# A change to a kernel

A Trainium2 kernel in raw Bass. Each change is traced through the code before it is run; then its result is given, and at the end why.

## The inputs

From the reference program:

~~~python
D_MODEL = 1024
BATCH = 1
SEQ = 512
DEPTH = 1
CONV_WIDTH = D_MODEL
CONV_K = 3
HEAD_DIM = 64
N_Q_HEADS = 8
N_KV_HEADS = 2
GQA_GROUP = N_Q_HEADS // N_KV_HEADS
WINDOW = 128
BLOCK = WINDOW
ROPE_THETA = 10000.0
Q_WIDTH = N_Q_HEADS * HEAD_DIM
KV_WIDTH = N_KV_HEADS * HEAD_DIM
D_FF = 2816
FFN_CONV_K = 3
EPS = 1e-5
IN_SIZES = (CONV_WIDTH, CONV_WIDTH, CONV_WIDTH, Q_WIDTH, KV_WIDTH, KV_WIDTH, D_MODEL, D_MODEL)
IN_WIDTH = sum(IN_SIZES)
IN_SPLITS = tuple(int(c) for c in np.cumsum(IN_SIZES)[:-1])
N_SB_HEADS = 8
N_FOX_HEADS = 8
SB_WIDTH = N_SB_HEADS * HEAD_DIM
FOX_WIDTH = N_FOX_HEADS * HEAD_DIM
MIX_WIDTH = SB_WIDTH + FOX_WIDTH
IN_WIDTH_2 = 3 * SB_WIDTH + 3 * FOX_WIDTH + N_FOX_HEADS
BLOCK_Q = 128
N_MOD = 9
EPS_2 = 1e-6
_drawn_inputs = setup_inputs
def setup_inputs(seed=0):
    out = dict(first_inputs(seed))
    for name, value in second_inputs(seed + 1).items():
        if name != "x":
            out[name + "_2"] = value
    return out
def setup_inputs(seed=0):
    import zlib
    import numpy as np
    out = dict(_drawn_inputs(seed))
    spreads = {}
    factors = {'b_attn_out': 4.341,
     'sinks': 5.548,
     'norm_ffn_w': 3.777,
     'ffn_conv_b': 5.4,
     'b_mod_2': 3.639,
     'g_ffn1_2': 6.342,
     'g_mix_2': 4.565,
     'g_q_2': 8.0,
     'g_k_2': 8.0,
     'g_ffn2_2': 7.942}
    for name, (base, spread) in spreads.items():
        noise = np.random.default_rng([zlib.crc32(name.encode()), seed]).standard_normal(out[name].shape)
        drawn = base * np.exp(spread * noise) if base else spread * noise
        out[name] = jnp.asarray(drawn.astype(out[name].dtype))
    for name, factor in factors.items():
        out[name] = (out[name] * factor).astype(out[name].dtype)
    return out
~~~

## The kernel

This version passes the check below. Parts that the changes do not touch are left out, as marked.

~~~python
from contextlib import ExitStack
import numpy as np
import concourse.bass as bass
from concourse import mybir
from concourse.alu_op_type import AluOpType as ALU
ACT = mybir.ActivationFunctionType
F32 = mybir.dt.float32
F32R = mybir.dt.float32r
I32 = mybir.dt.int32
AX_X = mybir.AxisListType.X
P = 128
SEQ = 512
TB = SEQ // P
D_MODEL = 1024
KC = D_MODEL // P
HEAD_DIM = 64
D_FF = 2816
FF_TILES = D_FF // P
FF_PARTS = (8, 8, 6)
N_SWA_HEADS = 8
IN1 = dict(cb=0, cc=1024, cx=2048, q=3072, k=3584, v=3712, gc=3840, ga=4864)
IN2 = dict(sq=0, sk=512, sv=1024, fq=1536, fk=2048, fv=2560, ff=3072)
N_FOX = 8
N_MOD = 9
MOD_TILES = N_MOD * KC
MOD_CHUNKS = N_MOD * KC
MOD_RING = 5
MOD_GROUPS = ((0, 20), (20, 36), (36, 56), (56, 72))
MOD_BANKS = [(t1 - t0) // 4 for t0, t1 in MOD_GROUPS]
EPS1 = 1e-5
EPS2 = 1e-6
MASKED = -1e30
ROPE_THETA = 10000.0
TWO_PI = 6.283185307179586
PI_A = 6.28125
PI_B = float(np.float32(TWO_PI - PI_A))
ROUND = 12582912.0
# ... lines 38 to 47 left out
N_STEPS = 8
N_SB = 4
HEAD_ORDER = (0, 1, 2, 3, 6, 4, 5, 7)
OPEN_STRIPS = 3
AUX = 7
LATE_BANK = ATT_BANKS[(N_STEPS - 1) % 2][1]
O_BANK = 7
W_N = 2 * P
# ... lines 56 to 85 left out
def ffn_units(name, a, a0, b, b0, down):
    t0 = 0
    for part, tiles in enumerate(FF_PARTS):
        stage_units((name, "up", part), [s for t in range(t0, t0 + tiles) for s in ((a, a0 + t * P, 0, KC), (b, b0 + t * P, 0, KC))])
        stage_units((name, "down", part), [(down, t * P, t0, tiles) for t in range(KC)])
# ... lines 91 to 95 left out
stage_units("w_o", [("w_o_2", t * P, 0, KC) for t in range(KC)])
ffn_units(2, "w2_gate_2", 0, "w2_up_2", 0, "w2_down_2")
N_UNITS = len(UNITS)
MOD_AT = {}
for _u in range(U["mix_out"] + 2, U[0, "down", 2]):
    _m = sum(map(len, MOD_AT.values()))
# ... lines 102 to 107 stand in the diff
    for _p in range(3):
        Y_FILL[_f, _p] = 16 + _f * FF_TILES + sum(FF_PARTS[:_p])
def constants():
    c = np.zeros((P, N_CONST), np.float32)
    p, f = np.arange(P)[:, None], np.arange(P)[None, :]
    half = HEAD_DIM // 2
    c[:, C_IDENT:C_IDENT + P] = p == f
    c[:, C_ROT:C_ROT + P] = np.where(f % HEAD_DIM < half, -1.0 * (p == f + half), 1.0 * (p == f - half))
# ... lines 116 to 124 left out
    c[:, C_FREQ] = np.float32(ROPE_THETA) ** (-(2.0 * (np.arange(P) % half)).astype(np.float32) / HEAD_DIM)
# ... lines 126 to 132 left out
def f32(t):
    return t.bitcast(F32)
def two_blocks(nc, d, out):
    ctx = ExitStack()
    with ctx:
        def sb(name, shape, dt=F32, stack=ctx):
            return stack.enter_context(nc.sbuf_tensor(name, shape, dt))
        def sem(name):
            return ctx.enter_context(nc.semaphore(name))
# ... lines 142 to 152 left out
        ones = sb("ones", [P, P])
# ... lines 154 to 159 left out
        sink_c = sb("sink_c", [P, N_SWA_HEADS])
        bf_c = sb("bf_c", [P, N_FOX])
        mod = sb("mod", [P, MOD_TILES])
        gains = sb("gains", [P, 6 * KC])
        c_act = sb("c_act", [P, KC])
        ssum = sb("ssum", [P, SEQ])
# ... lines 166 to 171 stand in the diff
        u_hi = sb("u_hi", [P, KC, SEQ], F32R)
        u_lo = sb("u_lo", [P, KC, SEQ], F32R)
        with ExitStack() as r1:
            heads = sb("heads", [P, 6, SEQ], F32, r1)
            fq, fk, nf = (sb(n, [P, SEQ], F32, r1) for n in ("fq", "fk", "nf"))
            f_wide = sb("f_wide", [P, TB, P], F32, r1)
            gate = sb("gate", [P, 3 * TB * N_FOX], F32, r1)
        with ExitStack() as r1:
            x_norm = sb("x_norm", [P, TB, D_MODEL], F32, r1)
# ... lines 181 to 184 left out
        with ExitStack() as r2:
            x_in = sb("x_in", [P, TB, D_MODEL], F32, r2)
            vec_rows = sb("vec_rows", [P, 3, P], F32, r2)
        with ExitStack() as r2:
            mod_raw = [sb(f"mod_raw{n}", [P, D_MODEL], F32, r2) for n in range(MOD_RING)]
# ... lines 190 to 218 left out
        ps = ctx.enter_context(nc.psum_tensor("ps", [P, 8, SEQ], F32))
# ... lines 220 to 222 left out
        HEADS = [slice(HEAD_DIM * n, HEAD_DIM * (n + 1)) for n in range(2)]
        raw_in = [sem(f"raw_in{n}") for n in range(SLOTS)]
        hi_cut, lo_cut, unit_done = sem("hi_cut"), sem("lo_cut"), sem("unit_done")
        bank_read = [sem(f"bank_read{n}") for n in range(2)]
        first_in, const_in, pos_landed, row_landed = (sem(n) for n in ("first_in", "const_in", "pos_landed", "row_landed"))
        x_landed = [sem(f"x_landed{tb}") for tb in range(TB)]
        vec_landed = [sem(f"vec_landed{t}") for t in range(len(VEC_TILES))]
        x_turned, x_set, vec_turned, vec_set = (sem(n) for n in ("x_turned", "x_set", "vec_turned", "vec_set"))
        warm_set, row_root, row_scaled, half_turned, half_hi, half_lo = (
            sem(n) for n in ("warm_set", "row_root", "row_scaled", "half_turned", "half_hi", "half_lo"))
        pool_set, const_set, tables_set = sem("pool_set"), sem("const_set"), sem("tables_set")
        angle_set, silu_c_set = sem("angle_set"), sem("silu_c_set")
# ... lines 235 to 240 stand in the diff
        rotated, roped, v_turned, v_set, k_copied, kv_set = (
            sem(n) for n in ("rotated", "roped", "v_turned", "v_set", "k_copied", "kv_set"))
        q_hi_set, q_lo_set, v_hi_set, v_lo_set = (sem(n) for n in ("q_hi_set", "q_lo_set", "v_hi_set", "v_lo_set"))
        w_scored, w_peak, w_exped, w_prob, w_turned, w_valued, w_out = (
            sem(n) for n in ("w_scored", "w_peak", "w_exped", "w_prob", "w_turned", "w_valued", "w_out"))
        p_hi_set, p_lo_set = sem("p_hi_set"), sem("p_lo_set")
        o_hi_set, o_lo_set, gated, g_set, ga_set, at_set = (
            sem(n) for n in ("o_hi_set", "o_lo_set", "gated", "g_set", "ga_set", "at_set"))
        mod_in = [sem(f"mod_in{n}") for n in range(MOD_RING)]
        mod_taken, mod_turned, mod_summed, mod_set = (sem(n) for n in ("mod_taken", "mod_turned", "mod_summed", "mod_set"))
        f_set, f_turned, f_sum, f_log, f_exp, fc_summed, fc_set, fc_turned, nf_set, aux_set = (
            sem(n) for n in ("f_set", "f_turned", "f_sum", "f_log", "f_exp", "fc_summed", "fc_set", "fc_turned", "nf_set", "aux_set"))
        proj_v, pv_turned = sem("proj_v"), sem("pv_turned")
        st_q_hi, st_q_lo, st_v_hi = (sem(n) for n in ("st_q_hi", "st_q_lo", "st_v_hi"))
        at_scored, at_valued, at_out, p_cut, pt_hi = (sem(n) for n in ("at_scored", "at_valued", "at_out", "p_cut", "pt_hi"))
        sb_soft, sb_kept, sb_masked, sb_later, sb_exped = (sem(n) for n in ("sb_soft", "sb_kept", "sb_masked", "sb_later", "sb_exped"))
        head_sq, head_total, head_root, head_normed = (sem(n) for n in ("head_sq", "head_total", "head_root", "head_normed"))
        fx_peak, fx_exped, fx_prob, fx_turned = (sem(n) for n in ("fx_peak", "fx_exped", "fx_prob", "fx_turned"))
        out_turned, out_copied, out_written = sem("out_turned"), sem("out_copied"), sem("out_written")
        def vcol(name, k=0):
            return vec[:, VEC[name] + k:VEC[name] + k + 1]
        def bank(b):
            return ps[:, b, :]
        def ubank(u):
            return ps[:, {U["w_o"] + 2: 3, U["w_o"] + 3: LATE_BANK}.get(u, u % 2), :]
# ... lines 266 to 269 left out
        def tri(banks, j):
            return ps[:, banks[TRI_BANK[j]], TRI_COL[j]:TRI_COL[j] + TRI_N[j]]
        def packed(banks):
            return [(banks[b], at, n) for b, at, n in PACKED]
        EPS_COL = {EPS1: small[:, 0:1], EPS2: small[:, 1:2], EPS1 * EPS2: small[:, 2:3]}
        plain_r = t_a[0][:, 2:2 + SEQ]
# ... lines 276 to 278 left out
        w_mod = d["w_mod_2"][0]
        out_tok = out[0].rearrange("(t p) n -> p t n", p=P)
        GAIN = {"mix": lambda c: vcol("norm_mix_w", c), "ffn0": lambda c: vcol("norm_ffn_w", c)}
        SHIFT = {"mix": None, "ffn0": None}
        for _s, _name in enumerate(("ffn1", "mix2", "ffn2")):
# ... lines 284 to 289 stand in the diff
        def half_bank(h, c):
            return ps[:, 2 + (h * KC + c) % TURN_BANKS, 0:HALF]
        def win_pieces(n):
            return (2 + 2 * (n % 2), 0, 512), (3 + 2 * (n % 2), 512, 384)
        def factor(s, c):
            return gains[:, (3 + s) * KC + c:(3 + s) * KC + c + 1]
        def load_vec(e, t):
            for name, n in VEC_TILES[t]:
                r = VEC[name] - t * P
                src = d[name]
                axes = "abcd"[:len(src.shape)]
                flat = src.rearrange(" ".join(axes) + " -> (" + " ".join(axes) + ")") if len(axes) > 1 else src
                e.dma_start(vec_rows[r:r + n, t, :], flat.rearrange("(r p) -> r p", p=P)).then_inc(vec_landed[t], 16)
        def sync(e):
# ... lines 304 to 322 left out
            for u in range(SLOTS, N_UNITS):
                e.wait_ge(unit_done, u - SLOTS + 1)
                load_strip(u)
                for m in MOD_AT.get(u - 1, ()):
                    k, s0 = m % KC, (m // KC) * D_MODEL
# ... lines 328 to 331 left out
                    e.dma_start(mod_raw[m % MOD_RING][:, :], w_mod[k * P:(k + 1) * P, s0:s0 + D_MODEL]).then_inc(mod_in[m % MOD_RING], 16)
        def scalar(e):
            own = [0]
            def after_own(ins):
                ins.then_inc(act_own, 1)
                own[0] += 1
                e.wait_ge(act_own, own[0])
            cut = [0]
            def cut_hi(u):
                if u >= N_UNITS or u < cut[0]:
                    return
                assert u == cut[0]
                cut[0] += 1
                n_k = UNITS[u][3]
                e.wait_ge(raw_in[u % SLOTS], 16 * (u // SLOTS + 1))
# ... lines 347 to 355 stand in the diff
                if groups:
                    e.wait_ge(mod_set, groups)
# ... lines 358 to 377 stand in the diff
                if tb == 0:
                    e.wait_ge(pool_set, 2)
                e.wait_ge(x_landed[tb], 16)
                after_own(e.activation(x_norm[:, tb, :], x_in[:, tb, :], ACT.Square, accum_out=ssq[:, tb:tb + 1]))
                after_own(e.activation(row_r[:, tb:tb + 1], ssq[:, tb:tb + 1], ACT.Ln, bias=EPS_COL[EPS1], scale=1.0 / D_MODEL))
                e.activation(row_r[:, tb:tb + 1], row_r[:, tb:tb + 1], ACT.Exp, scale=-0.5).then_inc(row_root, 1)
            def first_hi(h, c):
# ... lines 385 to 387 left out
                e.activation(u_hi[:, c, half(h)], half_bank(h, c), ACT.Copy, scale=GAIN["mix"](c)).then_inc(half_hi if h == 0 else u_hi_set, 1)
# ... lines 389 to 402 left out
            for n, c in enumerate(QKV):
# ... lines 404 to 408 left out
                dst = q1[:, c, :] if c < 4 else (k1[:, 0, :] if c == 4 else v_t)
                e.activation(dst, ubank(u), ACT.Identity, bias=vcol("b_in", IN1["q"] // P + c)).then_inc(bank_read[u % 2], 1)
                if n < 4:
                    for v in (2 * n, 2 * n + 1):
                        e.wait_ge(x_turned, v + 1)
                        e.activation(x[:, v, :], bank(2 + v % 2), ACT.Copy).then_inc(x_set, 1)
                if n == 2:
                    e.wait_ge(v_turned, 1)
                    e.activation(v1[:, :, :], bank(6).rearrange("p (t n) -> p t n", n=P), ACT.Copy).then_inc(v_set, 1)
# ... lines 418 to 421 left out
            for kv in range(2):
                e.wait_ge(k_copied, 2)
                e.activation(k1[:, kv, :], bank(2 + kv), ACT.Copy).then_inc(kv_set, 1)
            def stage_heads(n, q_src, k_src, v_src):
                e.activation(q_hi2, q_src, ACT.Copy, scale=SCALE).then_inc(q_hi_set, 1)
# ... lines 427 to 429 left out
            def stage_values(v_src):
                for h in range(2):
                    cols = slice(HEAD_DIM * h, HEAD_DIM * (h + 1))
                    e.activation(v_hi[:, :, h, cols], v_src(h), ACT.Copy).then_inc(v_hi_set, 1)
            def win_exp(n, head):
# ... lines 435 to 439 left out
                e.activation(es, nm, ACT.Exp, bias=sink_c[:, head:head + 1]).then_inc(w_exped, 1)
            def win_cut(n):
                e.wait_ge(w_turned, n + 1)
                for b, at, w in win_pieces(n):
                    e.activation(w_p_hi[:, at:at + w], ps[:, b, 0:w], ACT.Copy).then_inc(p_hi_set, 1)
            e.wait_ge(row_landed, 32)
            e.wait_ge(pool_set, 8)
            for r in range(4):
                for j in range(2):
                    t = 2 * r + j
                    for s, sec in enumerate(("cc", "cx", "cb", "gc")):
# ... lines 451 to 463 left out
                        if step == 5:
                            e.wait_ge(w_valued, 2 * r + 2)
                            e.activation(q1[:, r, :], bank(O_BANK), ACT.Copy).then_inc(w_out, 1)
                        cut_hi(u + 2)
                        if sec == "cc":
# ... lines 469 to 472 left out
                            e.activation(t_b[j][:, :], ubank(u), ACT.Identity, bias=vcol("b_in", IN1["cc"] // P + t)).then_inc(bank_read[u % 2], 1)
                        elif sec == "cb":
                            e.wait_ge(bank_read[u % 2], u // 2 + 1)
                            e.activation(y_hi[:, t, :], t_b[j][:, :], ACT.Copy).then_inc(y_hi_set, 1)
                        elif sec == "gc":
                            e.wait_ge(unit_done, u + 1)
                            e.activation(g_conv[:, t, :], ubank(u), ACT.Sigmoid, bias=vcol("b_in", IN1["gc"] // P + t)).then_inc(bank_read[u % 2], 1)
# ... lines 480 to 486 left out
            for t in range(KC):
# ... lines 488 to 492 left out
                e.activation(t_b[t % 2][:, :], ubank(u), ACT.Sigmoid, bias=vcol("b_in", IN1["ga"] // P + t)).then_inc(bank_read[u % 2], 1)
                cut_hi(u + 3)
                e.wait_ge(hidden_set, t + 1)
                e.activation(y_hi[:, t, :], t_b[t % 2][:, :], ACT.Copy).then_inc(y_hi_set, 1)
            residual(U["mix_out"], "ffn0")
            def ffn(f, last=None):
                for part, tiles in enumerate(FF_PARTS):
                    u0 = U[f, "up", part]
                    y0 = Y_FILL[f, part]
                    for t in range(tiles):
# ... lines 503 to 508 left out
                        if f == 0:
                            e.activation(t_a[j][:, 2:2 + SEQ], ubank(u), ACT.Copy).then_inc(bank_read[u % 2], 1)
                            e.wait_ge(hidden_pre, KC + g + 1)
                            e.activation(t_b[j][:, :], t_b[j][:, :], ACT.Silu).then_inc(hidden_act, 1)
                        else:
                            if t < 2:
                                e.wait_ge(u_lo_set, (FILL[f"ffn{f}"] + 1) * KC)
                            e.activation(t_b[j][:, :], ubank(u), ACT.Silu).then_inc(bank_read[u % 2], 1)
                        cut_hi(u + 3)
                        e.wait_ge(bank_read[(u + 1) % 2], (u + 1) // 2 + 1)
                        e.activation(y_hi[:, t, :], t_b[j][:, :], ACT.Copy).then_inc(y_hi_set, 1)
                    if part < 2:
                        residual(U[f, "down", part])
                if last:
                    residual(U[f, "down", 2], last)
            norm("ffn0", U[0, "up", 0])
# ... lines 525 to 531 stand in the diff
            p0 = U["proj"]
            NF = TB * N_FOX
            fa, fe, fl = (gate[:, n * NF:(n + 1) * NF] for n in range(3))
            def stage_q(q_src, n0):
                e.activation(q_hi2, q_src, ACT.Copy, scale=SCALE).then_inc(st_q_hi, 1)
            def stage_k(k_src):
                e.activation(k_hi2, k_src, ACT.Copy).then_inc(st_q_hi, 1)
            def take_v(i):
# ... lines 540 to 543 left out
                e.activation(v_t, ubank(u), ACT.Copy).then_inc(proj_v, 1)
            def stage_v(i):
                u = p0 + 3 * i + 2
                e.wait_ge(pv_turned, i + 1)
                for h in range(2):
                    cols = slice(HEAD_DIM * h, HEAD_DIM * (h + 1))
                    e.activation(v_hi[:, :, h, cols], ubank(u).rearrange("p (t n) -> p t n", n=P)[:, :, cols], ACT.Copy).then_inc(st_v_hi, 1)
            def sb_soft_plus(i, n):
# ... lines 552 to 557 left out
                e.activation(a[:, :], a[:, :], ACT.Ln, bias=1.0).then_inc(sb_soft, 1)
            def sb_weights(i, n):
                e.wait_ge(sb_later, 2 * i + n + 1)
                for b, at, w in packed(slot_banks(i, n)):
                    e.activation(att[n][:, at:at + w], ps[:, b, 0:w], ACT.Exp).then_inc(sb_exped, 1)
            def fox_exp(i, n):
# ... lines 564 to 566 left out
                for b in range(TB):
                    j = TB - 1 - b
                    ins = e.activation(att[n][:, TRI_OFF[j]:TRI_OFF[j] + TRI_N[j]], tri(slot_banks(i, n), j), ACT.Exp,
                                       bias=nm[:, b:b + 1], accum_out=den[:, b:b + 1])
                ins.then_inc(fx_exped, 1)
            def fox_cut(i, n):
                e.wait_ge(fx_turned, 2 * (i - N_SB) + n + 1)
                for b, at, w in packed(slot_banks(i, n)):
                    e.activation(p_hi[n][:, at:at + w], ps[:, b, 0:w], ACT.Copy).then_inc(pt_hi, 1)
            def square_q(t):
                e.wait_ge(head_normed, 2 * t)
                e.wait_ge(bank_read[(p0 + 3 * (N_SB + t)) % 2], (p0 + 3 * (N_SB + t)) // 2 + 1)
                e.activation(t_b[0][:, :], fq[:, :], ACT.Square).then_inc(head_sq, 1)
            def square_k(t):
                e.wait_ge(bank_read[(p0 + 3 * (N_SB + t) + 1) % 2], (p0 + 3 * (N_SB + t) + 1) // 2 + 1)
                e.activation(t_b[1][:, :], fk[:, :], ACT.Square).then_inc(head_sq, 1)
            def roots(i, t):
# ... lines 584 to 587 left out
                for c in range(2):
                    e.activation(t_b[c][:, :], t_b[c][:, :], ACT.Exp, scale=-0.5).then_inc(head_root, 1)
# ... lines 590 to 594 left out
            def take_q(i):
                u = p0 + 3 * i
                e.wait_ge(unit_done, u + 1)
                e.activation(fq[:, :], ubank(u), ACT.Copy).then_inc(bank_read[u % 2], 1)
# ... lines 599 to 621 left out
            for i in range(N_SB):
# ... lines 623 to 648 left out
                e.activation(heads[:, i, :], bank(slot_banks(i, 0)[0]), ACT.Copy).then_inc(at_out, 1)
                stage_v(i + 1)
            for i in range(N_SB, N_STEPS):
                u = p0 + 3 * (i + 1)
                t = i + 1 - N_SB
                last = i + 1 == N_STEPS
# ... lines 655 to 661 left out
                if last:
# ... lines 663 to 665 left out
                    e.activation(u_hi[:, i, :], bank(slot_banks(i, 0)[0]), ACT.Copy).then_inc(u_hi_set, 1)
# ... lines 667 to 679 left out
                if i + 2 == N_STEPS:
                    e.activation(u_hi[:, i, :], bank(slot_banks(i, 0)[0]), ACT.Copy).then_inc(u_hi_set, 1)
                else:
                    e.activation(heads[:, i, :], bank(slot_banks(i, 0)[0]), ACT.Copy).then_inc(at_out, 1)
# ... lines 684 to 691 left out
            for c in range(KC + 1):
                if c < KC:
                    cut_hi(u0 + c + 2)
                if c:
                    dst = out_sb[:, c - 1, :]
                    e.wait_ge(out_turned, c)
                    e.activation(dst, bank(2 + (c - 1) % 4), ACT.Copy).then_inc(out_copied, 1)
        def vector(e):
            own = [0]
            def after_own(ins):
                ins.then_inc(dve_own, 1)
                own[0] += 1
                e.wait_ge(dve_own, own[0])
            cut = [0]
            def cut_lo(u):
                if u >= N_UNITS or u < cut[0]:
                    return
                assert u == cut[0]
                cut[0] += 1
                n_k = UNITS[u][3]
# ... lines 712 to 719 stand in the diff
                    else:
                        e.wait_ge(summed_b, c)
                        e.scalar_tensor_tensor(out=ssum_b[:, :], in0=t_b[c % 2][:, :], scalar=w2e[:, c:c + 1], in1=ssum_b[:, :],
# ... lines 723 to 755 stand in the diff
                    cut_lo(u + 2)
# ... lines 757 to 772 stand in the diff
                    if u0 == U[1, "down", 0] and c < MOD_BANKS[2]:
                        mod_sum(2, c)
                if u0 == U[1, "down", 0]:
                    mod_finish(2)
            def mod_sum(g, k):
                t = MOD_GROUPS[g][0] + 4 * k
                e.wait_ge(mod_turned, sum(MOD_BANKS[:g]) + k + 1)
                e.tensor_reduce(mod[:, t:t + 4], bank(2 + k).rearrange("p (t n) -> p t n", n=P), AX_X, ALU.add).then_inc(mod_summed, 1)
            def mod_finish(g):
                t0, t1 = MOD_GROUPS[g]
                e.wait_ge(mod_summed, sum(MOD_BANKS[:g + 1]))
                after_own(e.tensor_tensor(mod[:, t0:t1], mod[:, t0:t1], vec[:, VEC["b_mod_2"] + t0:VEC["b_mod_2"] + t1], ALU.add))
                def mod_gain(s):
                    gain = gains[:, s * KC:(s + 1) * KC]
                    g_col = VEC[("g_ffn1_2", "g_mix_2", "g_ffn2_2")[s]]
                    sc = mod[:, (3 * s + 1) * KC:(3 * s + 2) * KC]
                    ins = e.scalar_tensor_tensor(out=gain, in0=sc, scalar=1.0, in1=vec[:, g_col:g_col + KC], op0=ALU.add, op1=ALU.mult)
                    if s == 0:
                        after_own(ins)
# ... lines 792 to 809 left out
            def mod_chunk(m):
# ... lines 811 to 813 left out
                if k == 0:
                    e.tensor_scalar(acc, r, c_act[:, 0:1], None, ALU.mult).then_inc(mod_taken, 1)
                else:
                    e.wait_ge(mod_taken, m)
                    e.scalar_tensor_tensor(out=acc, in0=r, scalar=c_act[:, k:k + 1], in1=acc, op0=ALU.mult, op1=ALU.add).then_inc(mod_taken, 1)
            def conv(dst, src, w_col, last_sem, bias=None):
# ... lines 820 to 824 left out
                e.scalar_tensor_tensor(out=dst, in0=src[:, 0:SEQ], scalar=w_col(0), in1=dst, op0=ALU.mult, op1=ALU.add).then_inc(last_sem, 1)
# ... lines 826 to 831 left out
            e.tensor_copy(vec[:, 0:VEC_ROWS[0]], ps[:, 7, 0:VEC_ROWS[0]]).then_inc(vec_set, 1)
            def scale_row(tb):
                e.wait_ge(row_root, tb + 1)
                e.tensor_scalar(x_norm[:, tb, :], x_in[:, tb, :], row_r[:, tb:tb + 1], None, ALU.mult).then_inc(row_scaled, 1)
            def first_lo(h, c):
                e.wait_ge(half_hi if h == 0 else u_hi_set, c + 1)
# ... lines 838 to 877 left out
            def rope(n):
                dst = q1[:, n - 1, :] if n else k1[:, 0, :]
# ... lines 880 to 897 left out
            def stage_values(n, v_src):
                for h in range(2):
                    cols = slice(HEAD_DIM * h, HEAD_DIM * (h + 1))
# ... lines 901 to 923 left out
            for r in range(4):
                for j in range(2):
                    t = 2 * r + j
                    for s, sec in enumerate(("cc", "cx", "cb", "gc")):
# ... lines 928 to 948 left out
                        elif sec == "cb":
                            e.wait_ge(unit_done, u + 1)
                            e.wait_ge(hidden_pre, t + 1)
                            e.scalar_tensor_tensor(out=y, in0=ubank(u), scalar=vcol("b_in", IN1["cb"] // P + t), in1=y,
                                                   op0=ALU.add, op1=ALU.mult).then_inc(bank_read[u % 2], 1)
                            e.wait_ge(y_hi_set, t + 1)
                            e.tensor_tensor(y_lo[:, t, :], y, f32(y_hi[:, t, :]), ALU.subtract).then_inc(y_lo_set, 1)
            for c in range(KC // 2):
                e.wait_ge(o_hi_set, c + 1)
                e.tensor_tensor(o_lo[:, c, :], q1[:, c, :], f32(o_hi[:, c, :]), ALU.subtract).then_inc(o_lo_set, 1)
            for c in range(KC):
# ... lines 960 to 963 left out
                e.tensor_tensor(g_conv[:, c, :], g_conv[:, c, :], ubank(u), ALU.mult).then_inc(bank_read[u % 2], 1)
            for t in range(KC):
# ... lines 966 to 971 left out
                e.scalar_tensor_tensor(out=t_a[j][:, 2:2 + SEQ], in0=ubank(u + 1), scalar=vcol("b_attn_out", t), in1=t_b[j][:, :],
                                       op0=ALU.add, op1=ALU.mult).then_inc(bank_read[(u + 1) % 2], 1)
                e.wait_ge(bank_read[(u + 1) % 2], (u + 1) // 2 + 1)
                e.tensor_tensor(t_b[j][:, :], t_a[j][:, 2:2 + SEQ], g_conv[:, t, :], ALU.add).then_inc(hidden_set, 1)
                e.wait_ge(y_hi_set, Y_FILL["merge"] + t + 1)
                e.tensor_tensor(y_lo[:, t, :], t_b[j][:, :], f32(y_hi[:, t, :]), ALU.subtract).then_inc(y_lo_set, 1)
# ... lines 978 to 980 left out
            def ffn(f, gain=None, last=None, final=False):
                for part, tiles in enumerate(FF_PARTS):
                    u0 = U[f, "up", part]
                    y0 = Y_FILL[f, part]
                    for t in range(tiles):
# ... lines 986 to 998 left out
                        e.tensor_tensor(t_b[j][:, :], t_b[j][:, :], ubank(u + 1), ALU.mult).then_inc(bank_read[(u + 1) % 2], 1)
                        e.wait_ge(y_hi_set, y0 + t + 1)
                        e.tensor_tensor(y_lo[:, t, :], t_b[j][:, :], f32(y_hi[:, t, :]), ALU.subtract).then_inc(y_lo_set, 1)
# ... lines 1002 to 1004 left out
                        if f == 1 and part == 0:
                            if t == 0:
                                e.wait_ge(plain_root, 1)
                            e.scalar_tensor_tensor(out=x[:, t, :], in0=x[:, t, :], scalar=vcol("norm_final_w", t), in1=plain_r,
                                                   op0=ALU.mult, op1=ALU.mult).then_inc(x_final, 1)
                        if f == 1 and part == 1 and t <= MOD_BANKS[3]:
                            if t < MOD_BANKS[3]:
                                mod_sum(3, t)
                            else:
                                mod_finish(3)
                    residual(U[f, "down", part], gain, last if part == 2 else None)
            norm("ffn0", U[0, "up", 0])
# ... lines 1017 to 1022 stand in the diff
            for k in range(MOD_BANKS[1]):
                mod_sum(1, k)
            mod_finish(1)
            ffn(1, lambda c: factor(0, c), "mix2")
            norm("mix2", U["gate_f"])
# ... lines 1028 to 1030 left out
            def stage_q(q_src, n0):
                e.wait_ge(st_q_hi, n0 + 1)
                return e.scalar_tensor_tensor(out=q_lo2, in0=q_src, scalar=SCALE, in1=f32(q_hi2), op0=ALU.mult, op1=ALU.subtract)
            def stage_k(k_src, n0):
                e.wait_ge(st_q_hi, n0 + 1)
                return e.tensor_tensor(k_lo2, k_src, f32(k_hi2), ALU.subtract)
            def stage_v(i):
                u = p0 + 3 * i + 2
                e.wait_ge(st_v_hi, 2 * i + 2)
                for h in range(2):
                    cols = slice(HEAD_DIM * h, HEAD_DIM * (h + 1))
                    ins = e.tensor_tensor(v_lo[:, :, h, cols], ubank(u).rearrange("p (t n) -> p t n", n=P)[:, :, cols], f32(v_hi[:, :, h, cols]), ALU.subtract)
# ... lines 1043 to 1048 left out
            def sb_cut(n, ready, n0):
                first = own[0]
                for k in range(4):
                    if k < 3:
                        _, at, w = PACKED[k]
                        e.wait_ge(ready, n0 + k + 1)
                        e.tensor_copy(p_hi[n][:, at:at + w], att[n][:, at:at + w]).then_inc(dve_own, 1)
                        own[0] += 1
                    if k:
                        _, at, w = PACKED[k - 1]
                        e.wait_ge(dve_own, first + k)
                        e.tensor_tensor(p_lo[n][:, at:at + w], att[n][:, at:at + w], f32(p_hi[n][:, at:at + w]), ALU.subtract).then_inc(p_cut, 1)
            def fox_peak(i, n):
# ... lines 1062 to 1069 left out
                e.tensor_tensor(nm, forget, mx, ALU.subtract).then_inc(fx_peak, 1)
# ... lines 1071 to 1079 left out
            def fox_cut(i, n):
                for k, (b, at, w) in enumerate(packed(slot_banks(i, n))):
                    e.wait_ge(pt_hi, 6 * (i - N_SB) + 3 * n + k + 1)
                    e.tensor_tensor(p_lo[n][:, at:at + w], ps[:, b, 0:w], f32(p_hi[n][:, at:at + w]), ALU.subtract).then_inc(p_cut, 1)
            def take_k(i):
                u = p0 + 3 * i + 1
                e.wait_ge(unit_done, u + 1)
                e.tensor_copy(fk[:, :], ubank(u)).then_inc(bank_read[u % 2], 1)
# ... lines 1088 to 1092 left out
            def stage_normed(i):
                n0 = staged(i - 1)
# ... lines 1095 to 1115 left out
            for i in range(N_SB):
                u = p0 + 3 * (i + 1)
                last = i + 1 == N_SB
# ... lines 1119 to 1137 left out
            for i in range(N_SB, N_STEPS):
                u = p0 + 3 * (i + 1)
                t = i + 1 - N_SB
                last = i + 1 == N_STEPS
# ... lines 1142 to 1171 left out
        def gpsimd(e):
# ... lines 1173 to 1180 left out
            e.wait_ge(mod_turned, sum(MOD_BANKS))
# ... lines 1182 to 1199 left out
            for n, at in enumerate((32, HEAD_DIM + 32)):
                rows = slice(at, at + N_FOX)
                e.wait_ge(aux_set, n + 1)
                e.tensor_tensor(gates[rows, :], nf[rows, :], f32(gates[rows, :]), ALU.subtract).then_inc(aux_set, 1)
            for c in range(KC):
                src = out_sb[:, c, :]
                e.wait_ge(out_copied, c + 1)
                e.dma_start(out_tok[:, :, c * P:(c + 1) * P], src.rearrange("p (t n) -> p t n", n=P)).then_inc(out_written, 16)
            e.wait_ge(out_written, 16 * KC)
        def tensor(e):
            def mm(out_, lhsT, rhs, start, stop=True, skip=False):
                return e.matmul(out_, lhsT, rhs, start=start, stop=stop, skip_group_check=skip)
# ... lines 1212 to 1217 left out
            def unit(u, acts, ready=None):
# ... lines 1219 to 1225 left out
                for k in range(n_k):
                    if ready:
                        e.wait_ge(ready[0], ready[1] + k + 1)
                    ins = three(ubank(u), (w_hi[c][:, k, :], w_lo[c][:, k, :]), (acts[0][:, k, :], acts[1][:, k, :]), k == 0, k == n_k - 1)
                ins.then_inc(unit_done, 1)
            def keep_busy(n, b=2):
                for _ in range(n):
                    mm(ps[:, b, 0:2 * P], ones_r[:, :], mask_win[:, :], True, True)
            def unit_pair(u, acts, ready):
# ... lines 1235 to 1237 left out
                        e.wait_ge(bank_read[v % 2], v // 2)
                for k in range(KC):
                    e.wait_ge(ready[0], ready[1] + k + 1)
                    for v in (u, u + 1):
                        c = v % SLOTS
                        ins = three(ubank(v), (w_hi[c][:, k, :], w_lo[c][:, k, :]), (acts[0][:, k, :], acts[1][:, k, :]), k == 0, k == KC - 1)
# ... lines 1244 to 1252 stand in the diff
                    v = n - TURN_BANKS + 1
                    if v <= KC:
                        e.wait_ge(half_lo, v)
                    else:
                        e.wait_ge(u_lo_set, v - KC)
                ins = turn(half_bank(tb // 2, c)[:, tb % 2 * P:(tb % 2 + 1) * P], x_norm[:, tb, c * P:(c + 1) * P])
                if tb % 2:
                    ins.then_inc(half_turned, 1)
            def half_strip(u, h, k):
                if k == 0 and h == 0:
                    e.wait_ge(lo_cut, u + 1)
                e.wait_ge(half_lo if h == 0 else u_lo_set, k + 1)
                ins = three(ubank(u)[:, half(h)], (w_hi[u][:, k, :], w_lo[u][:, k, :]), (u_hi[:, k, half(h)], u_lo[:, k, half(h)]), k == 0, k == KC - 1)
# ... lines 1266 to 1271 left out
            turn(ps[:, 7, 0:VEC_ROWS[0]], vec_rows[0:VEC_ROWS[0], 0, :], VEC_ROWS[0]).then_inc(vec_turned, 1)
# ... lines 1273 to 1295 left out
            for t in range(1, len(VEC_TILES)):
# ... lines 1297 to 1299 left out
                turn(ps[:, 7, t * P:t * P + rows], vec_rows[0:rows, t, :], rows).then_inc(vec_turned, 1)
            for k in range(KC):
                half_strip(1, 1, k)
            def rotate(n):
                dst = q1[:, n - 1, :] if n else k1[:, 0, :]
# ... lines 1305 to 1310 left out
                mm(bank(4 + n % 2), consts[:, C_ROT:C_ROT + P], dst, True, True).then_inc(rotated, 1)
# ... lines 1312 to 1365 left out
            def win_turn(n):
                e.wait_ge(w_prob, n + 1)
                for j in range(TB):
                    for b in range(j, min(j + 2, TB)):
                        src = att_a[:, b * W_N + (0 if b > j else P):b * W_N + (P if b > j else W_N)]
# ... lines 1371 to 1406 left out
            def ffn(f):
                for part, tiles in enumerate(FF_PARTS):
                    if part == 0:
                        unit_pair(U[f, "up", 0], u_act, (u_lo_set, FILL[f"ffn{f}"] * KC))
                    for t in range(2 if part == 0 else 0, 2 * tiles):
                        unit(U[f, "up", part] + t, u_act)
                    if f == 2 and part == 2:
                        break
                    if f == 1 and part == 0:
                        mod_turn(2)
                    for c in range(KC):
                        if f == 0 and part == 2 and c == 4:
                            mod_turn(0)
                        unit(U[f, "down", part] + c, y_act, (y_lo_set, Y_FILL[f, part]) if c == 0 else None)
                    if f == 1 and part == 0:
                        mod_turn(3)
            def mod_turn(g):
                t0, t1 = MOD_GROUPS[g]
                e.wait_ge(mod_taken, -(-t1 // KC) * KC)
                if g:
                    e.wait_ge(mod_summed, sum(MOD_BANKS[:g]))
                for t in range(t0, t1):
                    k = (t - t0) // 4
                    ins = turn(ps[:, 2 + k, ((t - t0) % 4) * P:((t - t0) % 4 + 1) * P], mod_acc[:, t, :])
                    if (t - t0) % 4 == 3:
                        ins.then_inc(mod_turned, 1)
            keep_busy(16)
            total("ffn0")
# ... lines 1435 to 1444 stand in the diff
            keep_busy(16)
            total("mix2")
            keep_busy(28)
            p0 = U["proj"]
            u = U["gate_f"]
            NF = TB * N_FOX
            fl = gate[:, 2 * NF:3 * NF]
            def project_v(i):
                e.wait_ge(proj_v, i + 1)
                for tb in range(TB):
                    ins = turn(ps[:, (p0 + 3 * i + 2) % 2, tb * P:(tb + 1) * P], v_t[:, tb * P:(tb + 1) * P])
                ins.then_inc(pv_turned, 1)
            def sb_scores(i):
                for j in (1, 2, 3, 0):
                    js, qs = slice(j * P, (j + 1) * P), slice(j * P, SEQ)
# ... lines 1460 to 1464 left out
            def second_head_free(i):
                if i == 0:
                    e.wait_ge(nf_set, 1)
                elif i + 1 == N_STEPS:
                    e.wait_ge(u_lo_set, FILL["heads"] * KC + 5)
                else:
                    e.wait_ge(at_out, i)
            def sb_suffix(i, n):
                for t in range(TB):
                    e.wait_ge(p_cut, cuts_before(i) + 3 * n + TRI_BANK[t] + 1)
                    for j in range(t + 1):
                        dst = tri(slot_banks(i, n), j)[:, (t - j) * P:]
# ... lines 1477 to 1539 left out
            for tb in range(TB):
                dst = ps[:, 6, tb * N_FOX:(tb + 1) * N_FOX]
# ... lines 1542 to 1549 left out
            for i in range(N_STEPS):
                u = p0 + 3 * (i + 1)
                last = i + 1 == N_STEPS
# ... lines 1553 to 1623 left out
~~~

## The check

Each version is built for the chip and then run in the instruction-level simulator with its race detector on. The run must end, and the outputs must be finite and agree with the reference within bounds. A version can fail by a data race, a semaphore race, a deadlock, NaN or inf, wrong values, a read of memory that it has not written, or a refusal by the build. The simulator fills memory that was never written with NaN and refuses most reads of bytes that still belong to an earlier tile.

## Change 1, to the kernel above

~~~diff
--- before.py
+++ after.py
@@ -102,6 +102,7 @@
     MOD_AT[_u] = list(range(_m, min(_m + (2 if 0 <= _u - U[0, "down", 0] < KC else 1), MOD_CHUNKS)))
 assert sum(map(len, MOD_AT.values())) == MOD_CHUNKS
 FILL = {"mix": 0, "ffn0": 1, "ffn1": 2, "mix2": 3, "heads": 4, "ffn2": 5}
+N_SQ, N_SUM, N_NORM = KC + 1, KC - 1, KC + 1
 SQ = {"ffn0": 0, "ffn1": 1, "mix2": 2, "ffn2": 3}
 Y_FILL = {"conv": 0, "merge": 8}
 for _f in range(3):
@@ -166,6 +167,7 @@
         rstd = sb("rstd", [P, SEQ])
         ssum_b = sb("ssum_b", [P, SEQ])
         w2e = sb("w2e", [P, KC])
+        w2_last = sb("w2_last", [P, P])
         t_a = [sb(f"t_a{n}", [P, SEQ + 2]) for n in range(2)]
         t_b = [sb(f"t_b{n}", [P, SEQ]) for n in range(2)]
         sb("align", [P, 32])
@@ -235,6 +237,8 @@
         act_own, dve_own, pe_own = sem("act_own"), sem("dve_own"), sem("pe_own")
         squared, summed, total_done, rstd_set = (sem(n) for n in ("squared", "summed", "total_done", "rstd_set"))
         normed, u_hi_set, u_lo_set = (sem(n) for n in ("normed", "u_hi_set", "u_lo_set"))
+        x_half, first_half_hi = sem("x_half"), sem("first_half_hi")
+        w2_set = sem("w2_set")
         summed_b, plain_total, plain_root, x_final = (sem(n) for n in ("summed_b", "plain_total", "plain_root", "x_final"))
         hidden_set, y_hi_set, y_lo_set, hidden_act = (sem(n) for n in ("hidden_set", "y_hi_set", "y_lo_set", "hidden_act"))
         hidden_pre = sem("hidden_pre")
@@ -284,6 +288,8 @@
             GAIN[_name] = lambda c, s=_s: gains[:, s * KC + c:s * KC + c + 1]
             SHIFT[_name] = lambda c, s=_s: mod[:, 3 * s * KC + c:3 * s * KC + c + 1]
         EPS_OF = {"mix": EPS1, "ffn0": EPS1, "ffn1": EPS1 * EPS2, "mix2": EPS2, "ffn2": EPS2}
+        def total_bank(h):
+            return ps[:, AUX - h, half(h)]
         ssq, row_r = small[:, 32:36], small[:, 36:40]
         def half(h):
             return slice(h * HALF, (h + 1) * HALF)
@@ -347,9 +353,10 @@
                 e.activation(w_hi[u % SLOTS][:, 0:n_k, :], w_raw[u % SLOTS][:, 0:n_k, :], ACT.Copy).then_inc(hi_cut, 1)
             def root(which):
                 e.preload_act_table_set(LN_EXP)
-                e.wait_ge(total_done, SQ[which] + 1)
-                after_own(e.activation(rstd[:, :], bank(AUX), ACT.Ln, bias=EPS_COL[EPS_OF[which]], scale=1.0 / D_MODEL))
-                e.activation(rstd[:, :], rstd[:, :], ACT.Exp, scale=-0.5).then_inc(rstd_set, 1)
+                for h in range(2):
+                    e.wait_ge(total_done, 2 * SQ[which] + h + 1)
+                    after_own(e.activation(rstd[:, half(h)], total_bank(h), ACT.Ln, bias=EPS_COL[EPS_OF[which]], scale=1.0 / D_MODEL))
+                    e.activation(rstd[:, half(h)], rstd[:, half(h)], ACT.Exp, scale=-0.5).then_inc(rstd_set, 1)
             def norm(which, first_unit, groups=0):
                 cut_hi(first_unit + 2)
                 root(which)
@@ -358,20 +365,28 @@
                 if first_unit:
                     e.wait_ge(unit_done, first_unit)
                 f = FILL[which]
-                n0 = [FILL[n] for n in ("ffn0", "ffn1", "mix2", "ffn2")].index(f) * KC
-                for c in range(KC):
-                    e.wait_ge(normed, n0 + c + 1)
-                    e.activation(u_hi[:, c, :], t_b[c % 2][:, :], ACT.Identity,
-                                 bias=SHIFT[which](c) if SHIFT[which] else 0.0).then_inc(u_hi_set, 1)
+                shift = SHIFT[which] or (lambda c: 0.0)
+                n0 = SQ[which] * N_NORM
+                for h in range(2):
+                    e.wait_ge(normed, n0 + h + 1)
+                    ins = e.activation(u_hi[:, 0, half(h)], t_b[0][:, half(h)], ACT.Identity, bias=shift(0))
+                    ins.then_inc(first_half_hi if h == 0 else u_hi_set, 1)
+                for c in range(1, KC):
+                    e.wait_ge(normed, n0 + c + 2)
+                    e.activation(u_hi[:, c, :], t_b[c % 2][:, :], ACT.Identity, bias=shift(c)).then_inc(u_hi_set, 1)
             def residual(u0, which=None):
                 for c in range(KC):
                     u = u0 + c
                     cut_hi(u + 2)
-                    if which:
+                    if which and c >= 2:
+                        e.wait_ge(summed, SQ[which] * N_SUM + c - 1)
+                    if which and c < KC - 1:
                         e.wait_ge(bank_read[u % 2], u // 2 + 1)
-                        if c >= 2:
-                            e.wait_ge(summed, SQ[which] * KC + c - 1)
                         e.activation(t_b[c % 2][:, :], x[:, c, :], ACT.Square).then_inc(squared, 1)
+                    elif which:
+                        for h in range(2):
+                            e.wait_ge(x_half, 2 * SQ[which] + h + 1)
+                            e.activation(t_b[c % 2][:, half(h)], x[:, c, half(h)], ACT.Square).then_inc(squared, 1)
             load_vec(e, 0)
             e.dma_start(pos32.bitcast(I32), d["positions"].broadcast_to([P, SEQ])).then_inc(pos_landed, 16)
             def row_norm(tb):
@@ -525,7 +540,7 @@
             ffn(0, "ffn1")
             norm("ffn1", U[1, "up", 0], 1)
             e.wait_ge(plain_total, 1)
-            after_own(e.activation(plain_r, bank(6), ACT.Ln, bias=EPS_COL[EPS1], scale=1.0 / D_MODEL))
+            after_own(e.activation(plain_r, bank(5), ACT.Ln, bias=EPS_COL[EPS1], scale=1.0 / D_MODEL))
             e.activation(plain_r, plain_r, ACT.Exp, scale=-0.5).then_inc(plain_root, 1)
             ffn(1, "mix2")
             norm("mix2", U["gate_f"], 3)
@@ -712,8 +727,8 @@
                 e.wait_ge(hi_cut, u + 1)
                 e.tensor_tensor(w_lo[u % SLOTS][:, 0:n_k, :], w_raw[u % SLOTS][:, 0:n_k, :], f32(w_hi[u % SLOTS][:, 0:n_k, :]), ALU.subtract).then_inc(lo_cut, 1)
             def add_square(which, c):
-                n = SQ[which] * KC + c
-                e.wait_ge(squared, n + 1)
+                n = SQ[which] * N_SUM + c
+                e.wait_ge(squared, SQ[which] * N_SQ + c + 1)
                 if which == "ffn1":
                     if c == 0:
                         e.tensor_scalar(ssum_b[:, :], t_b[0][:, :], w2e[:, 0:1], None, ALU.mult).then_inc(summed_b, 1)
@@ -723,33 +738,40 @@
                                                op0=ALU.mult, op1=ALU.add).then_inc(summed_b, 1)
                 if c == 0:
                     if SQ[which]:
-                        e.wait_ge(total_done, SQ[which])
+                        e.wait_ge(total_done, 2 * SQ[which])
                     e.tensor_copy(ssum[:, :], t_b[0][:, :]).then_inc(summed, 1)
                 else:
                     e.wait_ge(summed, n)
                     e.tensor_tensor(ssum[:, :], ssum[:, :], t_b[c % 2][:, :], ALU.add).then_inc(summed, 1)
             def norm(which, first_unit):
                 f = FILL[which]
-                order = [FILL[n] for n in ("ffn0", "ffn1", "mix2", "ffn2")].index(f)
-                n0 = order * KC
-                def low(c):
-                    e.wait_ge(u_hi_set, f * KC + c + 1)
+                n0 = SQ[which] * N_NORM
+                def low(c, cols=slice(0, SEQ), ready=None):
+                    if ready is None:
+                        e.wait_ge(u_hi_set, f * KC + c + 1)
+                    else:
+                        e.wait_ge(*ready)
+                    dst, src, hi = u_lo[:, c, cols], t_b[c % 2][:, cols], f32(u_hi[:, c, cols])
                     if SHIFT[which] is None:
-                        e.tensor_tensor(u_lo[:, c, :], t_b[c % 2][:, :], f32(u_hi[:, c, :]), ALU.subtract).then_inc(u_lo_set, 1)
-                    else:
-                        e.scalar_tensor_tensor(out=u_lo[:, c, :], in0=t_b[c % 2][:, :], scalar=SHIFT[which](c), in1=f32(u_hi[:, c, :]),
-                                               op0=ALU.add, op1=ALU.subtract).then_inc(u_lo_set, 1)
+                        return e.tensor_tensor(dst, src, hi, ALU.subtract)
+                    return e.scalar_tensor_tensor(out=dst, in0=src, scalar=SHIFT[which](c), in1=hi, op0=ALU.add, op1=ALU.subtract)
+                def scaled(c, cols=slice(0, SEQ)):
+                    e.scalar_tensor_tensor(out=t_b[c % 2][:, cols], in0=x[:, c, cols], scalar=GAIN[which](c), in1=rstd[:, cols],
+                                           op0=ALU.mult, op1=ALU.mult).then_inc(normed, 1)
                 cut_lo(first_unit + 2)
-                e.wait_ge(rstd_set, SQ[which] + 1)
-                e.wait_ge(summed, SQ[which] * KC + KC)
-                for c in range(KC):
-                    if c >= 2:
-                        low(c - 2)
-                        e.wait_ge(u_lo_set, f * KC + c - 1)
-                    e.scalar_tensor_tensor(out=t_b[c % 2][:, :], in0=x[:, c, :], scalar=GAIN[which](c), in1=rstd[:, :],
-                                           op0=ALU.mult, op1=ALU.mult).then_inc(normed, 1)
-                low(KC - 2)
-                low(KC - 1)
+                for h in range(2):
+                    e.wait_ge(rstd_set, 2 * SQ[which] + h + 1)
+                    scaled(0, half(h))
+                if which == "ffn1":
+                    e.wait_ge(plain_total, 1)
+                scaled(1)
+                low(0, half(0), (first_half_hi, SQ[which] + 1))
+                low(0, half(1)).then_inc(u_lo_set, 1)
+                for c in range(2, KC):
+                    e.wait_ge(u_lo_set, f * KC + c - 1)
+                    scaled(c)
+                    low(c - 1).then_inc(u_lo_set, 1)
+                low(KC - 1).then_inc(u_lo_set, 1)
             def residual(u0, gain=None, which=None):
                 for c in range(KC):
                     u = u0 + c
@@ -757,16 +779,21 @@
                     e.wait_ge(unit_done, u + 1)
                     if u0 == U[1, "down", 0] and c == 0:
                         e.wait_ge(x_final, KC)
-                    if gain is None:
-                        ins = e.tensor_tensor(x[:, c, :], x[:, c, :], ubank(u), ALU.add)
-                    else:
-                        ins = e.scalar_tensor_tensor(out=x[:, c, :], in0=ubank(u), scalar=gain(c), in1=x[:, c, :], op0=ALU.mult, op1=ALU.add)
-                    ins.then_inc(bank_read[u % 2], 1)
+                    halves = [half(0), half(1)] if which and c == KC - 1 else [slice(0, SEQ)]
+                    for cols in halves:
+                        if gain is None:
+                            ins = e.tensor_tensor(x[:, c, cols], x[:, c, cols], ubank(u)[:, cols], ALU.add)
+                        else:
+                            ins = e.scalar_tensor_tensor(out=x[:, c, cols], in0=ubank(u)[:, cols], scalar=gain(c), in1=x[:, c, cols], op0=ALU.mult, op1=ALU.add)
+                        ins.then_inc(x_half if len(halves) > 1 else bank_read[u % 2], 1)
+                    if len(halves) > 1:
+                        e.wait_ge(x_half, 2 * SQ[which] + 2)
+                        e.nop().then_inc(bank_read[u % 2], 1)
                     if which == "ffn1" and c >= 4:
                         mod_sum(0, c - 4)
                         if c == KC - 1:
                             mod_sum(0, 4)
-                    if which:
+                    if which and c < KC - 1:
                         add_square(which, c)
                     for m in MOD_AT.get(u, ()):
                         mod_chunk(m)
@@ -1017,6 +1044,7 @@
             w_col = VEC["norm_final_w"]
             after_own(e.tensor_tensor(w2e[:, :], vec[:, w_col:w_col + KC], vec[:, w_col:w_col + KC], ALU.mult))
             after_own(e.tensor_scalar(w2e[:, :], w2e[:, :], EPS2, None, ALU.add))
+            e.tensor_scalar(w2_last[:, :], ones[:, :], w2e[:, KC - 1:KC], None, ALU.mult).then_inc(w2_set, 1)
             ffn(0, None, "ffn1")
             mod_finish(0)
             norm("ffn1", U[1, "up", 0])
@@ -1244,9 +1272,13 @@
                         if k == KC - 1:
                             ins.then_inc(unit_done, 1)
             u_act, y_act, o_act = (u_hi, u_lo), (y_hi, y_lo), (o_hi, o_lo)
-            def total(which):
-                e.wait_ge(summed, (SQ[which] + 1) * KC)
-                mm(bank(AUX), ones[:, :], ssum[:, :], True, True).then_inc(total_done, 1)
+            def total(which, sums=ssum, last=ones):
+                e.wait_ge(summed, (SQ[which] + 1) * N_SUM)
+                for h in range(2):
+                    mm(total_bank(h), ones[:, :], sums[:, half(h)], True, False)
+                for h in range(2):
+                    e.wait_ge(squared, SQ[which] * N_SQ + KC + h)
+                    mm(total_bank(h), last[:, :], t_b[1][:, half(h)], False, True).then_inc(total_done, 1)
             def turn_half(tb, c):
                 n = tb // 2 * KC + c
                 if n >= TURN_BANKS:
@@ -1435,10 +1467,11 @@
             keep_busy(28)
             ffn(0)
             keep_busy(20)
-            e.wait_ge(summed_b, KC)
-            mm(bank(AUX), ones[:, :], ssum_b[:, :], True, True).then_inc(total_done, 1)
-            e.wait_ge(summed, (SQ["ffn1"] + 1) * KC)
-            mm(bank(6), ones[:, :], ssum[:, :], True, True).then_inc(plain_total, 1)
+            e.wait_ge(summed_b, KC - 1)
+            e.wait_ge(w2_set, 1)
+            total("ffn1", ssum_b, w2_last)
+            mm(bank(5), ones[:, :], ssum[:, :], True, False)
+            mm(bank(5), ones[:, :], t_b[1][:, :], False, True).then_inc(plain_total, 1)
             mod_turn(1)
             keep_busy(12, 0)
             ffn(1)
~~~

### Trace

1. The hunks in order.
- Constants: `N_SQ, N_SUM, N_NORM` = 9, 7, 9.
- New SBUF tensor `w2_last` [128,128]; new semaphores `x_half`, `first_half_hi`, `w2_set`.
- `total_bank(h)` = `ps[:, AUX - h, half(h)]`: bank 7 left half, bank 6 right half.
- Scalar `root`, `norm`: per half; `total_done`, `rstd_set`, `normed`, `first_half_hi`, `u_hi_set`.
- Scalar `residual`: chunk 7 squared in halves on `x_half`.
- Scalar `plain_r` reads bank 5, not bank 6.
- Vector `add_square` recounted; vector `norm` split for chunk 0; the wait `summed >= SQ*KC+KC` is removed.
- Vector `residual`: chunk 7 in halves, then a `nop` increments `bank_read`; no `add_square` for chunk 7.
- Vector writes `w2_last`.
- Tensor `total`: two groups in banks 7 and 6, adding `t_b[1]`; the plain total moves to bank 5.

2. Counts. Per norm: `squared` 7+2 = 9, `summed` 7, `normed` 2+1+6 = 9, `total_done` 2, `rstd_set` 2, `x_half` 2, `first_half_hi` 1. `u_hi_set` gets 1+7 = 8 and `u_lo_set` 1+6+1 = 8, so `FILL * KC` stays valid. For "ffn1" (SQ=1): `total` waits `summed>=14` and `squared>=17`, `18`, which are the two half squares; `root` waits `total_done>=3`, `4`. Scalar `residual` at c=7 waits `summed>=7+6`, which is `add_square(5)`, the last reader of `t_b[1]`. `summed_b` reaches 7. Every wait is reachable.

3. Is `t_b[1]` overwritten while tensor still reads it? `scaled(1)` follows `rstd_set>=2*SQ+2`, which follows `total_done>=2*SQ+2`, the last matmul on `t_b[1]` in `total`. For "ffn1" the bank 5 matmul also reads it, and `e.wait_ge(plain_total, 1)` precedes `scaled(1)`. `scaled(0, half(0))` writes `t_b[0]`, last read by `add_square(6)`, whose `summed` increment `total` awaited; the `ssum_b` read is covered by `summed_b>=7`. This holds.

4. Do both halves of `low(0)` finish before `scaled(2)` overwrites `t_b[0]`? `low(0, half(0))` carries no increment; `low(0, half(1))` increments `u_lo_set`. The Trainium skill, "PSUM — Partial Sum Buffer", states that the VectorE queue is strict FIFO and that updates attached to an engine instruction fire on its completion. The passing `stage_v` and `fox_exp` likewise signal only on the last of several instructions, but the argument here rests on the FIFO statement. Scalar's read of `t_b[0]` half 0 is covered by `first_half_hi`, half 1 by `u_hi_set>=f*8+1`.

5. The `nop`. That same page says an increment on a trailing `nop` is no completion signal. Here `e.wait_ge(x_half, 2 * SQ[which] + 2)` stands first, so both reads of `ubank(u)` are complete when it fires. `bank_read[u % 2]` still gains one per unit. The next write of `ssum` at c=0 waits `total_done>=2*SQ`; for "mix2" the bank 5 read of `ssum` is behind vector's `plain_total` wait.

6. `w2_last`. Vector writes it from `ones` and `w2e` after `after_own` on `w2e`; tensor waits `w2_set>=1`. As `lhsT`, row k holds `w2e[k,7]`, so the product is the weighted sum over partitions. All operands are fp32 in SBUF, outputs are 256 or 512 columns. The two groups lie in different banks, so neither `start` clears the other's bits. The tensor adds 512 bytes per partition; the total cannot be formed from the printed lines.

7. Bank 6 is now written by every `total`. For "ffn0" the last printed reader is the `v1` copy, long before; lines 1371 to 1406 are left out. `mod_turn(0)` fills banks 2+k for k=0..4, so bank 6 is read by `mod_sum(0, 4)`:
`e.tensor_reduce(mod[:, t:t + 4], bank(2 + k)..., AX_X, ALU.add).then_inc(mod_summed, 1)`.
In vector `residual` with `which == "ffn1"`: c=4 reads bank 2, c=5 bank 3, c=6 bank 4, c=7 bank 5 and then bank 6.

8. What ordered those reads against tensor's writes before? At c=7 the old order was `mod_sum(0, 3)`, `mod_sum(0, 4)`, then `add_square("ffn1", 7)`. The old bank 6 matmul waited `summed>=16`, raised by an instruction queued after both reductions. The change removes `add_square` for c=7, and that ordering goes with it.

9. What orders them now? Tensor's sequence after `ffn(0)`: `keep_busy(20)` on bank 2, `summed_b>=7`, `w2_set>=1`, `summed>=14`, then
`mm(total_bank(h), ones[:, :], sums[:, half(h)], True, False)` for h=0 and h=1.
`summed` reaches 14 at `add_square("ffn1", 6)`, in vector's c=6 trip. `mod_sum(0, 4)` is issued in the c=7 trip, after it. The h=1 matmul writes bank 6, columns of `half(1)`, and `mod_sum(0, 4)` reads all 512 columns of bank 6. No `mod_summed` wait precedes the write: the first is in `mod_turn(1)`, `e.wait_ge(mod_summed, sum(MOD_BANKS[:g]))` = 5, which comes after `total` and after the bank 5 matmuls. In the other direction `mod_sum` waits only `mod_turned>=5`. The two accesses are unordered on every schedule.

10. The later waits do not help. `squared>=17`, `18` depend on `x_half>=3`, `4`, raised by the two half adds, which vector issues before `mod_sum(0, 3)`. So the accumulating matmul into bank 6 and both `mm(bank(5), ...)` are also unordered with the reductions; bank 5 is read by `mod_sum(0, 3)`. The diff's context shows these tensor lines without a gap from `keep_busy(20)` to `mod_turn(1)`, so no hidden wait lies between. If the matmul lands first, `mod[:, 16:20]` takes sums of squares in place of two of its tiles.

11. Remaining places. `mod_turn(1)` writes banks 2 to 5, `MOD_BANKS[1]` = 4, so t=32..35 land in bank 5, which scalar now reads for `plain_r` after `plain_total>=1`. `mod_turn(1)` waits `mod_taken>=40` and `mod_summed>=5`, neither tied to that scalar read, and scalar reads bank 5 only after all of `norm("ffn1")`. That is a second unordered pair, later in time. At "mix2", matmuls after the `gate_f` unit write `ps[:, 6, ...]`, and `root` reads bank 6; deciding lines are left out.

12. Weighing. Counts agree, so no deadlock is expected, and no new operand is illegal; the `nop` increment is guarded. The first fault met should be the tensor write to bank 6 in `total("ffn1", ...)` against vector's `mod_sum(0, 4)`, with bank 5 against `mod_sum(0, 3)` beside it and bank 5 under `mod_turn(1)` after. These lack an ordering edge regardless of timing, so the race detector is expected to report a PSUM data race before any wrong values are compared.

Verdict before the run: it fails with a data race (chance of passing: 3 in 100).

### Result

The version failed with a data race.

~~~text
PsumBankConflict: PSUM bank conflict (core 0): DVE READ(ps) and the earlier PE WRITE(ps) both use PSUM bank 6, partitions 0-31, and nothing orders them: the earlier instruction is PE instruction #3726 and engine DVE is only synchronized with PE instructions through #3704.
Prior Instruction I-9771 :  PE Matmult out=[dt.float32@ps_set+3328:[[4096, 128], [1, 256]]] in=[dt.float32@ssum_b_set+256:[[512, 128], [1, 256]], dt.float32@ones_set:[[128, 128], [1, 128]]] start_tensor_calc=True stop_tensor_calc=False tile_size=(128, 128) tile_position=(0, 0) 
Current Instruction I-4117 : DVE TensorReduce wait:S[mod_turned]>=5 out=[dt.float32@mod_set+16:[[72, 128], [1, 4]]] in=[dt.float32@ps_set+3072:[[4096, 128], [128, 4], [1, 128]]] op=AluOpType.add axis=AxisListType.X  update:S[mod_summed]++1
~~~

## Trying a fix

Step 9 found it: the message's PE matmul on `ssum_b`, output at `ps` offset 3328, is the h=1 one in bank 6, and DVE's `mod_sum(0, 4)` reads from 3072. A repair needs `mod_summed` at 5 before `total`. Step 11's bank 5 reuse by `mod_turn(1)` is mended too: the plain total moves to bank 7 behind `rstd_set`.

~~~diff
--- before.py
+++ after.py
@@ -541,5 +541,5 @@
             norm("ffn1", U[1, "up", 0], 1)
             e.wait_ge(plain_total, 1)
-            after_own(e.activation(plain_r, bank(5), ACT.Ln, bias=EPS_COL[EPS1], scale=1.0 / D_MODEL))
+            after_own(e.activation(plain_r, bank(AUX), ACT.Ln, bias=EPS_COL[EPS1], scale=1.0 / D_MODEL))
             e.activation(plain_r, plain_r, ACT.Exp, scale=-0.5).then_inc(plain_root, 1)
             ffn(1, "mix2")
@@ -1470,7 +1470,9 @@
             e.wait_ge(summed_b, KC - 1)
             e.wait_ge(w2_set, 1)
+            e.wait_ge(mod_summed, MOD_BANKS[0])
             total("ffn1", ssum_b, w2_last)
-            mm(bank(5), ones[:, :], ssum[:, :], True, False)
-            mm(bank(5), ones[:, :], t_b[1][:, :], False, True).then_inc(plain_total, 1)
+            e.wait_ge(rstd_set, 2 * SQ["ffn1"] + 1)
+            mm(bank(AUX), ones[:, :], ssum[:, :], True, False)
+            mm(bank(AUX), ones[:, :], t_b[1][:, :], False, True).then_inc(plain_total, 1)
             mod_turn(1)
             keep_busy(12, 0)
~~~

The five reductions finish before `total` touches bank 6, and they need only turns already issued. `rstd_set` at 3 follows the `Ln` that reads bank 7, so the full bank can be reused; `mod_turn(1)` stays in banks 2 to 5. Neither wait needs later tensor work, so no deadlock is seen. The risk is another fault that the first one hid: bank 6 around `gate_f` and the attention, or the instructions that signal only on their last half. Chance of passing: 77 in 100.

The patched version passed the check.

The run confirms that the patched version builds and passes the simulator's check; it was not run on a chip. The patch cures the fault with a real edge. It gives up an overlap: the bank 7 opening matmul also waits for all five reductions, and the plain total waits for the first `Exp` of `root`. The bank 5 pair with `mod_turn(1)` was never reported, so the move to bank 7 is argued from the code, not proven by a run of its own.

## Why change 1 failed

The rule comes from the Trainium skill, "PSUM — Partial Sum Buffer": two engines on one bank and quadrant need a semaphore between them, even at different columns. Before the change, the bank 6 matmul waited for the `summed` increment of chunk 7, which vector queued behind both late reductions.

On a chip, an overlap raises `PSUM_COLLISION` by that page, and a matmul landing first corrupts `mod[:, 18:20]` (not run).

The trace in hindsight. Step 9 decided it, naming the exact pair, and step 8 named the lost `summed>=16` ordering. The patched version's pass settles that the build accepted the kernel: the space doubt of step 6 and the `nop` of step 5, which the patch leaves in place, did not block it. The bank 5 pair of step 10 and the `mod_turn(1)` pair of step 11 were not reported, the failing run having stopped first; the patched version has neither. Step 7's "ffn0" question about bank 6 and step 11's `gate_f` question rested on left-out lines; the patch leaves both unchanged and passes the simulator.

To carry over. When a change drops the last increment of a counted semaphore or moves a matmul output to another PSUM bank, list every read and write that another engine makes of the bank in the quadrants the matmul writes. Check that a semaphore still orders each against the matmul: those before it by an increment raised at or after the access (on a `nop` only behind a wait or an explicit drain that covers the access) that the matmul waits on, those after it by a wait on the matmul's completion.
